# Two-layer hybrid of retention, stick-breaking attention and gated convolution

A Trainium2 kernel in raw Bass, and a series of changes to it. Each change is traced through the code, then its result is given.

A hardware loop runs `DEPTH` layers over 1024 prompt tokens and 32 decode tokens, and inside it every engine walks the same Python list `STEPS` and emits its own share of each step. The tensor engine projects weight blocks into two alternating PSUM ring banks and forms scores, retention and page products; scalar and vector evacuate PSUM, and with pool they gate and split operands into high and low parts. The sync queue loads decay tables, states and cache pages and stores keys, values and states, while the scalar queue loads `w_raw`, one block at a time. Order comes from semaphores wrapped in `Signal`: `mark` records the running count that an event reaches, and `at` returns that count as the threshold of a wait. As an engine may wait for an event that a later block of the source marks, the thresholds come from a `counts` table filled beforehand.

## The inputs

The reference program's inputs, by name, type and shape:

~~~text
x_prompt: float32 [1, 1024, 1024]
x_sample: float32 [8, 4, 1024]
state_ret: float32 [2, 8, 6, 64, 64]
cache_k: float32 [2, 20, 128, 6, 64]
cache_v: float32 [2, 20, 128, 6, 64]
state_conv: float32 [2, 8, 30, 256]
page_table: int32 [8, 2]
norm_pre: float32 [2, 1024]
w_in: float32 [2, 1024, 3840]
ret_gn_w: float32 [2, 384]
sb_bias: float32 [2, 6]
conv_dw_w: float32 [2, 31, 256]
conv_dw_b: float32 [2, 256]
conv_ln_w: float32 [2, 256]
conv_ln_b: float32 [2, 256]
conv_pw_w: float32 [2, 256, 256]
w_out: float32 [2, 1024, 1024]
norm_post: float32 [2, 1024]
~~~

## The kernel

This version passes the check below. Parts that the changes do not touch are left out, as marked.

~~~python
from contextlib import ExitStack
import numpy as np
import concourse.bass as bass
from concourse import mybir
F32 = mybir.dt.float32
F32R = mybir.dt.float32r
BF16 = mybir.dt.bfloat16
I32 = mybir.dt.int32
ALU = mybir.AluOpType
ACT = mybir.ActivationFunctionType
D_MODEL, SEQ, DEPTH = 1024, 1024, 2
DEC_BATCH, DEC_SEQ, PAST_LEN, PAGE = 8, 4, 256, 128
HEAD_DIM, HEADS, CONV_W, CONV_K = 64, 6, 256, 31
N_PAGES = PAST_LEN // PAGE
N_POOL = DEC_BATCH * N_PAGES * 5 // 4
ROPE_BASE, EPS = 10000.0, 1e-6
P = 128
KB = D_MODEL // P
NS = DEC_BATCH * DEC_SEQ
NT = SEQ + NS
CH = 3
CW = NT // CH
QB = SEQ // P
LAST = NT - P
PAIRS = HEADS // 2
CB = CONV_W // P
HIST = CONV_K - 1
PROJ = [
# ... lines 29 to 32 left out
OUT = [("out", f) for f in range(KB)]
BLOCKS = PROJ + OUT
FIRST_COLUMN = {"rq": 0, "rk": 3, "rv": 6, "rg": 9, "sq": 12, "sk": 15, "sv": 18, "sg": 21, "ca": 24, "cb": 26, "cg": 28}
MIX_SLOT = {"r": 0, "s": PAIRS, "c": 2 * PAIRS}
GLU_SLOT = [2, 5]
UNITS = []
# ... lines 39 to 43 left out
NEVER = -(2.0 ** 100)
E_MAX = 2.0 ** 62
EXP_LN = "natural_log_exp_and_others"
C_ID, C_TRI, C_ONE, C_BLK, C_CH, C_ROT, C_CAUSAL, C_CAUSAL9, C_BATCH9, C_EPS = 0, 128, 256, 384, 512, 640, 768, 896, 928, 936
C_NEG = 937
C_ALL = C_NEG + P
D_Q, D_K, D_Q9, D_BOTH9, D_K9, D_STEP, D_STEP9 = 0, 256, 384, 448, 480, 608, 609
D_ALL = 610
V_PRE, V_POST, V_GN, V_BIAS, V_DW, V_DWB, V_LNW, V_LNB, V_PW = 0, 8, 16, 19, 25, 87, 89, 91, 93
V_ALL = 93 + CB * CONV_W
def shape_constants():
# ... lines 55 to 72 left out
    c[:, C_CAUSAL9:C_CAUSAL9 + NS] = own & (row[:, None] <= col[None, :])
    c[:, C_BATCH9:C_BATCH9 + DEC_BATCH] = (row[:, None] >= 0) & (row[:, None] // DEC_SEQ == np.arange(DEC_BATCH)[None, :])
    c[:, C_EPS] = EPS
    c[:, C_NEG:C_NEG + P] = -1.0
    masks = np.zeros((P, P + 2 * NS), f)
    masks[:, :P] = np.where(i[:, None] < i[None, :], 0.0, NEVER)
    ok = own & (row[:, None] < col[None, :])
    ok = np.repeat(ok.reshape(P, DEC_BATCH, 1, DEC_SEQ), 2, axis=2).reshape(P, 2 * NS)
    masks[:, P:] = np.where(ok, 0.0, NEVER)
    inv = np.power(f(ROPE_BASE), (-2.0 * np.arange(half, dtype=f) / HEAD_DIM).astype(f)).astype(f)
# ... lines 83 to 87 left out
        lg = np.log(1.0 - 2.0 ** (-5.0 - (2 * p + i // HEAD_DIM)))[:, None]
        t = np.arange(P)[None, :]
        q = np.exp((t + 1) * lg)
        q9 = np.exp((col[None, :] % DEC_SEQ + 1) * lg)
        for h in range(2):
            mine = i[:, None] // HEAD_DIM == h
            d[p, :, D_Q + h * P:D_Q + (h + 1) * P] = q * mine
            d[p, :, D_Q9 + h * NS:D_Q9 + (h + 1) * NS] = q9 * mine
        d[p, :, D_BOTH9:D_BOTH9 + NS] = q9
        d[p, :, D_K:D_K + P] = np.exp(-(t + 1) * lg) * HEAD_DIM ** -0.5
        d[p, :, D_K9 + P - NS:D_K9 + P] = np.exp(-(col[None, :] % DEC_SEQ + 1) * lg) * HEAD_DIM ** -0.5
        d[p, :, D_STEP] = np.exp(P * lg[:, 0]) * HEAD_DIM
        d[p, :, D_STEP9] = np.exp(DEC_SEQ * lg[:, 0]) * HEAD_DIM
    return c, masks.astype(mybir.dt.np(BF16)), turn, d
class Signal:
    def __init__(self, sem, counts, complete):
        self.sem, self.counts, self.complete, self.n = sem, counts, complete, 0
    def mark(self, event, by=1):
        self.n += by
        self.counts[event] = self.n
        return by
    def alias(self, event):
        self.counts[event] = self.n
    def at(self, event):
        return self.counts[event] if self.complete else 1
def schedule():
    index = {b: n for n, b in enumerate(BLOCKS)}
    def project(name, j):
        return [("proj", index[(name, j)], c) for c in range(CH)]
    def turned(name, p):
        a = project(name, p)
        return [a[0], a[1], ("rot", name, p, 0), a[2], ("rot", name, p, 1), ("rot", name, p, 2)]
    def values(name, p):
        return project(name, p) + [("vtok", name, p, j) for j in range(CH)]
    def retention_blocks(p):
        return turned("rq", p) + turned("rk", p) + values("rv", p)
    def stick_blocks(p):
        return project("sq", p) + project("sk", p) + values("sv", p)
    def retention(p):
        main = [[("att", p, n)] * (n <= QB) + [("ro", p, n - 1)] * (n > 0) for n in range(QB + 2)]
        return main + [[("ds9", p, 0)], [("ds9", p, 1)]]
    def group_norm(p):
        return [("gn_mean", p, 0), ("gn_mean", p, 1), ("gn_var", p, 0), ("gn_mean", p, 2), ("gn_var", p, 1), ("gn_var", p, 2)]
    def cost(step):
        return {"proj": 8, "taps": 2}.get(step[0], 1)
    def between(main, filler, weights=None):
        weights = weights or [1] * len(main)
        whole, out, done, spent, passed = sum(map(cost, filler)), [], 0, 0, 0
        for group, weight in zip(main, weights):
            out += group
            passed += weight
            while done < len(filler) and (spent + cost(filler[done]) / 2) * sum(weights) <= whole * passed:
                spent += cost(filler[done])
                out.append(filler[done])
                done += 1
        return out + filler[done:]
    taps = [("taps", s) for s in range(1, CONV_K)]
    conv_norm = []
    for c in range(CH):
        conv_norm += [("ln_mean", c), ("ln_var", c)]
    conv_norm += [("ln_act", b) for b in range(CB)] + [("pw", c) for c in range(CH)]
    fill = [
        project("ca", 0) + project("cb", 0) + project("ca", 1) + project("cb", 1) + [("glu_rest",)]
        + between([[x] for x in retention_blocks(0)], taps[:10]),
        between([[x] for x in retention_blocks(1)], taps[18:])
        + between(retention(1), group_norm(0) + project("rg", 0) + project("sg", 0)) + group_norm(1) + project("rg", 1),
        between([[x] for x in retention_blocks(2)], conv_norm)
        + between(retention(2), project("cg", 0) + project("cg", 1) + project("sg", 1)) + group_norm(2) + project("rg", 2),
    ]
    ahead = [[], between(retention(0), taps[10:18]), []]
    steps = [("norm", c) for c in range(CH)]
    for p in range(PAIRS):
        steps += between([[x] for x in stick_blocks(p)], ahead[p])
        main, weights = [[("score", p, 0)]], [2]
        for u, (_, _, width) in enumerate(UNITS):
            main.append([("score", p, u + 1)] if u + 1 < len(UNITS) else [])
            main.append([("stop", p, u)])
            main.append([("weigh", p, u)])
            weights += [2 + width / 256] * 3
        n = len(fill[p]) - (6 if p == 0 else 3)
        late = fill[p][n:]
        steps += between(main, fill[p][:n], weights)
        steps += [("sample_z", p)] + late[:2] + [("sample_t", p)] + late[2:3] + [("sample_v", p)] + late[3:]
    steps += project("sg", PAIRS - 1)
    steps += [("split", c) for c in range(CH)]
    for f in range(KB):
        steps += project("out", f)
    steps += [("post", c) for c in range(CH)]
    return steps
def build(nc, io, counts):
    complete = bool(counts)
    STEPS = schedule()
    ctx = ExitStack()
    with ctx:
        def sb(name, shape, dt=F32):
            return ctx.enter_context(nc.sbuf_tensor(name, shape, dt))
        def bank(name):
            return ctx.enter_context(nc.psum_tensor(name, [P, 512], F32))
        sems = []
        def sig(name):
            sems.append(ctx.enter_context(nc.semaphore(name)))
            return Signal(sems[-1], counts.setdefault(name, {}), complete)
        H_hi = sb("H_hi", [P, KB, NT], F32R)
        H_lo = sb("H_lo", [P, KB, NT], F32R)
        MX = sb("MX", [P, KB, NT])
        w_raw = sb("w_raw", [P, KB * P])
        w_hi = sb("w_hi", [P, 2, KB * P], F32R)
        w_lo = sb("w_lo", [P, 2, KB * P], F32R)
        const = sb("const", [P, C_ALL])
        masks = sb("masks_sb", [P, P + 2 * NS], BF16)
        ident_b = sb("ident_b", [P, P], BF16)
        turn = sb("turn_sb", [P, 2, NT])
        decay = sb("decay_sb", [P, D_ALL])
        vec = sb("vec_sb", [P, V_ALL])
        pages = sb("pages", [1, DEC_BATCH * N_PAGES], I32)
        ret_q = sb("ret_q", [P, NT])
        ret_k = sb("ret_k", [P, NT])
# ... lines 205 to 217 left out
        state = sb("state", [P, P])
        state9 = sb("state9", [P, DEC_BATCH, P])
        qd = sb("qd", [P, 2, 2, P])
        kd = sb("kd", [P, 2, P])
# ... lines 222 to 225 left out
        weight = sb("weight", [P, 2, 512])
        v_own = hx[:].rearrange("p a n -> p (a n)")[:, 0:512].rearrange("p (b e) -> p b e", b=DEC_BATCH // 2)
        keep = sb("keep", [P, 512])
        stop9 = sb("stop9", [P, 3, 2 * NS])
        weight9 = stop9
        page = sb("page", [P, DEC_BATCH * N_PAGES, P])
        glu9 = sb("glu9", [P, CB, DEC_BATCH, HIST + DEC_SEQ])
        ring = [bank("ring0"), bank("ring1")]
        Z = [bank(f"Z{i}") for i in range(4)]
        TOT, AV = bank("TOT"), bank("AV")
        def cc(a, n=P):
            return const[:, a:a + n]
        ident, negtri, ones, blk, ch_mean, rotm = (cc(a) for a in (C_ID, C_TRI, C_ONE, C_BLK, C_CH, C_ROT))
        causal, causal9, batch9, eps, negones = cc(C_CAUSAL), cc(C_CAUSAL9, NS), cc(C_BATCH9, DEC_BATCH), cc(C_EPS, 1), cc(C_NEG)
        def vv(a, n=1):
            return vec[:, a:a + n]
        pw = vec[:, V_PW:V_PW + CB * CONV_W].rearrange("p (k n) -> p k n", k=CB)
        def cs(c):
            return slice(c * CW, (c + 1) * CW)
# ... lines 245 to 248 left out
        U = len(UNITS)
        z9 = Z[0][:, 0:6 * NS]
        def of_head(a, h):
            return a.rearrange("p (g h t) -> p g h t", h=2, t=DEC_SEQ)[:, :, h, :]
        s_vec = sig("s_vec")
        s_decay = sig("s_decay")
        s_w = sig("s_w")
        s_state9 = sig("s_state9")
        s_pagek = sig("s_pagek")
# ... lines 258 to 261 left out
        s_stout = sig("s_stout")
        s_vout = sig("s_vout")
        s_whi = sig("s_whi")
        s_wlo = sig("s_wlo")
        s_full = sig("s_full")
        s_sqa = sig("s_sqa")
# ... lines 268 to 306 left out
        s_load = ctx.enter_context(nc.semaphore("s_load"))
        s_zero = ctx.enter_context(nc.semaphore("s_zero"))
        s_keep = ctx.enter_context(nc.semaphore("s_keep"))
        s_chunk = [ctx.enter_context(nc.semaphore(f"s_chunk{c}")) for c in range(CH)]
        s_first_square = ctx.enter_context(nc.semaphore("s_first_square"))
        s_first_sum = ctx.enter_context(nc.semaphore("s_first_sum"))
        with nc.Block() as block:
            @block.sync
            def _(sp):
                for c in range(CH):
                    sp.dma_start(MX[:, :, cs(c)], io["xT"][:, :, cs(c)]).then_inc(s_chunk[c], 16)
                sp.dma_start(const[:], io["const"]).then_inc(s_load, 16)
                sp.dma_start(masks[:], io["masks"]).then_inc(s_load, 16)
                sp.dma_start(turn[:], io["turn"]).then_inc(s_load, 16)
                sp.dma_start(pages[:], io["page_table"]).then_inc(s_load, 16)
                sp.dma_start(io["yT"], io["xT"]).then_inc(s_keep, 16)
                sp.wait_ge(s_load, 16 * 4)
                sp.wait_ge(s_keep, 16)
            @block.scalar
            def _(act):
                nc.scalar.preload_act_table_set(EXP_LN)
                for n in range(CH * KB):
                    c, k = divmod(n, KB)
                    if k == 0:
                        act.wait_ge(s_chunk[c], 16)
                    if n >= 2:
                        act.wait_ge(s_first_sum, n - 1)
                    nc.scalar.activation(squares[:, n % 2, :], xs[k][:, cs(c)], ACT.Square).then_inc(s_first_square, 1)
            @block.vector
            def _(dve):
                nc.vector.memset(sb_q[:], 0.0).then_inc(s_zero, 1)
                for n in range(CH * KB):
                    c, k = divmod(n, KB)
                    s = squares[:, n % 2, :]
                    dve.wait_ge(s_first_square, n + 1)
                    if k == 0:
                        nc.vector.tensor_copy(xsq[:, c, :], s).then_inc(s_first_sum, 1)
                    else:
                        dve.wait_ge(s_first_sum, n)
                        nc.vector.tensor_tensor(xsq[:, c, :], xsq[:, c, :], s, ALU.add).then_inc(s_first_sum, 1)
                dve.wait_ge(s_load, 16 * 4)
                nc.vector.tensor_copy(ident_b[:], ident).then_inc(s_zero, 1)
                dve.wait_ge(s_zero, 2)
                dve.wait_ge(s_first_sum, CH * KB)
        loop = ExitStack()
        l = loop.enter_context(nc.Fori(0, DEPTH))
        def of_layer(name, *more):
            a = io[name][bass.ds(l, 1)]
            names = "abcdef"[:len(a.shape) - 1]
            a = a.rearrange(f"z {' '.join(names)} -> (z {names[0]}) {' '.join(names[1:])}")
            for i in more:
                a = a[i]
            return a
        jobs = {}
        for step in STEPS:
            if step[0] in ("norm", "proj", "rot", "vtok", "att", "ro", "ds9", "gn_mean", "gn_var", "ln_mean", "ln_var", "post"):
                jobs[step] = len(jobs)
            if step[0] == "pw":
                for b in range(CB):
                    jobs[("pw", b, step[1])] = len(jobs)
        in_order = list(jobs)
        def in_ring(job):
            return ring[jobs[job] % 2][:, 0:CW]
        def bank_of(job):
            return ring[jobs[job] % 2]
        def scores_of(p, n, w):
            return bank_of(("att", p, n))[:, 0:2 * P].rearrange("p (h w) -> p h w", h=2)[:, :, 0:w]
        def turned_keys(p, n):
            return bank_of(("att", p, n))[:, 2 * P:3 * P]
        def outputs_of(p, n):
            return bank_of(("ro", p, n))[:, 0:P]
        def increment(p, n):
            return bank_of(("ro", p, n))[:, P:2 * P]
        def drained(job):
            kind = job[0]
            if kind == "norm":
                s = s_ln
            elif kind == "proj":
                name = BLOCKS[job[1]][0]
                s = {"sq": s_q, "rg": s_gate, "sg": s_gate, "cg": s_gate, "out": s_sqo}.get(name, s_copy)
            elif kind == "rot":
                s = s_rotb
# ... lines 389 to 401 left out
        def job_of(name, j, c):
            return ("proj", BLOCKS.index((name, j)), c)
        rot_uses = [s for s in STEPS if s[0] == "rot"]
        sq_uses, root_uses, gate_uses = [], [], []
        for step in STEPS:
            if step[0] == "gn_mean":
                sq_uses += [("gn_var", step[1], step[2])]
            if step[0] == "ln_mean":
                sq_uses += [("ln_var", step[1], b) for b in range(CB)]
            if step[0] in ("norm", "gn_var", "ln_var", "post"):
                root_uses.append(step)
            if step[0] == "proj" and BLOCKS[step[1]][0] in ("cb", "rg", "sg", "cg") and step[2] == CH - 1:
                gate_uses.append(BLOCKS[step[1]])
            if step[0] == "ln_act":
                gate_uses.append(step)
        v_uses = [s for s in STEPS if s[0] == "vtok" and s[3] == CH - 1]
        layer = ExitStack()
        block = layer.enter_context(nc.Block())
        @block.sync
        def _(sp):
            def load_pair(p):
                if p > 0:
                    sp.wait_ge(s_st.sem, s_st.at((p - 1, QB, 1)))
                    sp.wait_ge(s_dec.sem, s_dec.at((p - 1, QB)))
                    sp.wait_ge(s_stout.sem, s_stout.at(p - 1))
                sp.dma_start(decay[:], io["decay"][p]).then_inc(s_decay.sem, s_decay.mark(p, 16))
                sp.dma_start(state9[:], of_layer("state_ret", p)).then_inc(s_state9.sem, s_state9.mark(p, 16))
            def load_pages(p, name, s):
                for i in range(DEC_BATCH * N_PAGES):
                    a = io[name][bass.ds(l, 1), bass.ds(page_ids[i], 1), p]
                    sp.dma_start(page[:, i, :], a.rearrange("z y p n -> (z y p) n")).then_inc(s.sem, s.mark(p, 16))
            def store_y(m):
                c, k = divmod(m, KB)
                sp.wait_ge(s_new.sem, s_new.at(m))
                sp.dma_start(io["yT"][:, k, cs(c)], MX[:, k, cs(c)]).then_inc(s_out.sem, s_out.mark("all", 16))
            sp.dma_start(vec[:], of_layer("vec")).then_inc(s_vec.sem, s_vec.mark("vec", 16))
            load_pair(0)
            page_ids = [sp.value_load(pages[0:1, i:i + 1], min_val=0, max_val=N_POOL - 1) for i in range(DEC_BATCH * N_PAGES)]
            sp.dma_start(glu9[:, :, :, 0:HIST], of_layer("state_conv")).then_inc(s_hist.sem, s_hist.mark("hist", 16))
            load_pages(0, "cache_k", s_pagek)
            for step in STEPS:
                kind = step[0]
                if kind == "glu_rest":
                    sp.wait_ge(s_glu.sem, s_glu.at("rest"))
                    sp.wait_ge(s_hist.sem, s_hist.at("hist"))
                    for b in range(CB):
                        sp.dma_start(of_layer("conv_p")[:, b], glu[b][:, SEQ - HIST:SEQ]).then_inc(s_out.sem, s_out.mark("conv", 16))
                    sp.dma_start(of_layer("conv_s"), glu9[:, :, :, DEC_SEQ:]).then_inc(s_out.sem, s_out.mark("conv", 16))
                elif kind == "vtok" and step[1] == "sv" and step[3] == 0:
                    p = step[2]
                    sp.wait_ge(s_copy.sem, s_copy.at(job_of("sv", p, CH - 1)))
                    sp.dma_start(of_layer("k_rows", p), sb_k[:]).then_inc(s_vout.sem, s_vout.mark(p, 16))
                    sp.dma_start(of_layer("v_rows", p), v_rows[:]).then_inc(s_vout.sem, s_vout.mark(p, 16))
                elif kind == "ds9" and step[2] == 1:
                    p = step[1]
                    sp.wait_ge(s_st.sem, s_st.at((p, QB, 1)))
                    sp.dma_start(of_layer("state_p", p), state[:]).then_inc(s_stout.sem, s_stout.mark(p, 16))
                    sp.dma_start(of_layer("state_s", p), state9[:]).then_inc(s_stout.sem, s_stout.mark(p, 16))
                    if p < PAIRS - 1:
                        load_pair(p + 1)
                elif kind == "sample_z":
                    sp.wait_ge(s_z.sem, s_z.at((step[1], "sample")))
                    load_pages(step[1], "cache_v", s_pagev)
                elif kind == "sample_v" and step[1] < PAIRS - 1:
                    sp.wait_ge(s_av.sem, s_av.at((step[1], "sample")))
                    load_pages(step[1] + 1, "cache_k", s_pagek)
                elif kind == "post":
                    for k in range(KB):
# ... lines 470 to 472 left out
                        else:
                            sp.wait_ge(s_ds.sem, s_ds.at((PAIRS - 1, QB, 1)))
                        sp.dma_start(hx[:, n % 2, :], io["yT"][:, k, cs(step[1])]).then_inc(
                            s_x[n % 2].sem, s_x[n % 2].mark(n, 16))
                        if n >= 1:
# ... lines 478 to 480 left out
            sp.wait_ge(s_stout.sem, s_stout.at(PAIRS - 1))
            sp.wait_ge(s_vout.sem, s_vout.at(PAIRS - 1))
        @block.tensor
        def _(pe):
            def claim(job):
                if jobs[job] >= 2:
                    pe.wait_ge(*drained(in_order[jobs[job] - 2]))
            for step in STEPS:
                kind = step[0]
                if kind == "norm":
                    claim(step)
                    nc.tensor.matmul(in_ring(step), ones, xsq[:, step[1], :], start=True, stop=True).then_inc(
                        s_full.sem, s_full.mark(step))
                elif kind == "proj":
                    i, c = step[1:]
                    claim(step)
                    if c == 0:
                        pe.wait_ge(s_wlo.sem, s_wlo.at(i))
                    if i == 0 or i == len(PROJ):
                        src = "norm" if i == 0 else "split"
                        pe.wait_ge(s_hlo.sem, s_hlo.at((src, c, KB - 1)))
# ... lines 502 to 532 left out
                elif kind == "ro":
# ... lines 534 to 549 left out
                    if n == QB:
                        pe.wait_ge(s_state9.sem, s_state9.at(p))
                        for b in range(DEC_BATCH):
                            q = slice(b * DEC_SEQ, (b + 1) * DEC_SEQ)
                            last = nc.tensor.matmul(out[:, q], state9[:, b, :], qd9[:, q], start=False,
                                                    stop=(b == DEC_BATCH - 1), skip_group_check=True)
                    last.then_inc(s_ro.sem, s_ro.mark((p, n)))
                    if n < QB:
# ... lines 558 to 599 left out
                elif kind == "score":
                    p, u = step[1:]
                    kb, q0, n = UNITS[u]
                    for h in range(2):
                        if u >= 2:
                            pe.wait_ge(s_a.sem, s_a.at((p, u - 2, h)))
                        elif h == 0 and u == 0:
                            if p > 0:
                                pe.wait_ge(s_a.sem, s_a.at((p - 1, "sample")))
# ... lines 609 to 648 left out
                elif kind == "sample_z":
                    p = step[1]
                    w = 2 * NS
                    zs = z9.rearrange("p (g b n) -> p g b n", g=3, b=DEC_BATCH)
                    q9 = sb_q[:, :, SEQ:NT].rearrange("p h (b t) -> p b h t", b=DEC_BATCH)
                    pe.wait_ge(s_a.sem, s_a.at((p, U - 1, 1)))
                    pe.wait_ge(s_pagek.sem, s_pagek.at(p))
                    nc.tensor.matmul(z9[:, 2 * w:3 * w], sb_k[:, LAST:NT], q9, start=True, stop=False, skip_group_check=True)
                    nc.tensor.matmul(z9[:, 2 * w:3 * w], ident_b[:], masks[:, P:P + w], start=False, stop=False, skip_group_check=True)
                    for b in range(DEC_BATCH):
                        for g in range(N_PAGES):
                            last = nc.tensor.matmul(zs[:, g, b], page[:, b * N_PAGES + g, :], q9[:, b], start=False,
                                                    stop=False, skip_group_check=True)
                    last.then_inc(s_z.sem, s_z.mark((p, "sample")))
# ... lines 663 to 671 left out
                elif kind == "sample_v":
# ... lines 673 to 676 left out
                    pe.wait_ge(s_o.sem, s_o.at((p, U - 1)))
                    nc.tensor.matmul(AV[:, 0:w], sb_v[:, QB, :], weight9[:, 2, :], start=True, stop=False, skip_group_check=True)
                    for b in range(DEC_BATCH):
                        for g in range(N_PAGES):
                            q = slice(b * 2 * DEC_SEQ, (b + 1) * 2 * DEC_SEQ)
                            last = nc.tensor.matmul(AV[:, q], page[:, b * N_PAGES + g, :], weight9[:, g, q],
                                                    start=False, stop=(b == DEC_BATCH - 1 and g == N_PAGES - 1), skip_group_check=True)
                    last.then_inc(s_av.sem, s_av.mark((p, "sample")))
                elif kind == "post":
                    claim(step)
                    pe.wait_ge(s_mid.sem, s_mid.at(("sum", KB - 1, step[1])))
                    nc.tensor.matmul(in_ring(step), ones, sumsq[:, step[1], :], start=True, stop=True).then_inc(
                        s_full.sem, s_full.mark(step))
        @block.scalar
        def _(act):
            def load_weights(i):
                if i < len(BLOCKS):
                    if i > 0:
                        act.wait_ge(s_wlo.sem, s_wlo.at(i - 1))
                    act.dma_start(w_raw[:], of_layer("w", i)).then_inc(s_w.sem, s_w.mark(i, 16))
            def weights_hi(i):
                if i < len(BLOCKS):
                    act.wait_ge(s_w.sem, s_w.at(i))
                    if i >= 2:
                        act.wait_ge(s_full.sem, s_full.at(("proj", i - 2, CH - 1)))
                    nc.scalar.activation(w_hi[:, i % 2, :], w_raw[:], ACT.Copy).then_inc(s_whi.sem, s_whi.mark(i))
            def root(src, scale, use):
                n = root_uses.index(use)
                if n >= 1:
                    old = root_uses[n - 1]
                    if old[0] == "norm":
                        act.wait_ge(s_hx.sem, s_hx.at((old[1], KB - 1)))
                    elif old[0] == "post":
                        act.wait_ge(s_scaled.sem, s_scaled.at((old[1], KB - 1)))
                    else:
# ... lines 712 to 716 left out
            def square(src, use):
                n = sq_uses.index(use)
                if n >= 2:
                    old = sq_uses[n - 2]
                    act.wait_ge(s_full.sem, s_full.at(old if old[0] == "gn_var" else old[:2]))
                nc.scalar.activation(squares[:, n % 2, :], src, ACT.Square).then_inc(s_sqa.sem, s_sqa.mark(use))
            def gate_free(use):
                n = gate_uses.index(use)
                if n >= 1:
                    old = gate_uses[n - 1]
                    s = s_mid if old[0] == "ln_act" else (s_glu if old[0] == "cb" else s_mix)
                    act.wait_ge(s.sem, s.at(old))
            def sigmoid(src, use, **affine):
                nc.scalar.activation(gate[:], src, ACT.Sigmoid, **affine).then_inc(s_sig.sem, s_sig.mark(use))
                nc.scalar.preload_act_table_set(EXP_LN)
            def exp_scores(p, u):
                kb, q0, n = UNITS[u]
                if u >= 2:
                    act.wait_ge(s_za.sem, s_za.at((p, u - 2, 1)))
                    if UNITS[u - 2][0] > 0:
                        act.wait_ge(s_tot.sem, s_tot.at((p, u - 2)))
                elif p > 0:
                    act.wait_ge(s_tot.sem, s_tot.at((p - 1, U - 1)))
                for h in range(2):
                    act.wait_ge(s_z.sem, s_z.at((p, u, h)))
                    nc.scalar.activation(stop[:, (2 * u + h) % 4, 0:n], Z[2 * (u % 2) + h][:, 0:n], ACT.Exp,
                                         bias=vv(V_BIAS + 2 * p + h)).then_inc(s_e.sem, s_e.mark((p, u, h)))
            def ln_scores(p, u):
                n = UNITS[u][2]
                for h in range(2):
                    s = stop[:, (2 * u + h) % 4, 0:n]
                    act.wait_ge(s_min.sem, s_min.at((p, u, h)))
                    nc.scalar.activation(s, s, ACT.Ln, bias=1.0).then_inc(s_l.sem, s_l.mark((p, u, h)))
            load_weights(0)
            act.wait_ge(s_vec.sem, s_vec.at("vec"))
            weights_hi(0)
            load_weights(1)
            for step in STEPS:
                kind = step[0]
                if kind == "norm":
                    c = step[1]
                    act.wait_ge(s_full.sem, s_full.at(step))
                    root(in_ring(step), 1.0 / D_MODEL, step)
                    for k in range(KB):
                        act.wait_ge(s_hx.sem, s_hx.at((c, k)))
                        nc.scalar.activation(H_hi[:, k, cs(c)], hx[:, k % 2, :], ACT.Copy).then_inc(
                            s_hhi.sem, s_hhi.mark(("norm", c, k)))
                elif kind == "proj":
                    i, c = step[1:]
                    name, j = BLOCKS[i]
                    if c == 0:
                        weights_hi(i + 1)
                    elif c == 2:
                        load_weights(i + 2)
                    act.wait_ge(s_full.sem, s_full.at(step))
                    src = in_ring(step)
                    if name in ("rq", "rk"):
                        n = rot_uses.index(("rot", name, j, c))
                        if n >= 2:
                            act.wait_ge(s_rope.sem, s_rope.at(rot_uses[n - 2]))
                        nc.scalar.activation(raw_rot[:, n % 2, :], src, ACT.Copy).then_inc(s_copy.sem, s_copy.mark(step))
                    elif name in ("rv", "sv"):
                        n = v_uses.index(("vtok", name, j, CH - 1))
                        if c == 0 and n > 0:
                            act.wait_ge(s_full.sem, s_full.at(v_uses[n - 1]))
                            if name == "rv":
                                act.wait_ge(s_vout.sem, s_vout.at(j))
                        nc.scalar.activation(v_rows[:, cs(c)], src, ACT.Copy).then_inc(s_copy.sem, s_copy.mark(step))
                    elif name == "sk":
                        if j > 0 and c == 0:
                            act.wait_ge(s_z.sem, s_z.at((j - 1, "sample")))
                            act.wait_ge(s_vout.sem, s_vout.at(j - 1))
                        nc.scalar.activation(sb_k[:, cs(c)], src, ACT.Copy).then_inc(s_copy.sem, s_copy.mark(step))
                    elif name == "ca":
                        act.wait_ge(s_hx.sem, s_hx.at((CH - 1, KB - 1)))
                        nc.scalar.activation(glu[j][:, cs(c)], src, ACT.Copy).then_inc(s_copy.sem, s_copy.mark(step))
                    elif name in ("cb", "rg", "sg", "cg"):
                        if c == 0:
                            gate_free((name, j))
                        nc.scalar.activation(gate[:, cs(c)], src, ACT.Copy).then_inc(s_copy.sem, s_copy.mark(step))
                        if c == CH - 1:
                            act.wait_ge(s_copy.sem, s_copy.at(step))
# ... lines 799 to 808 left out
                elif kind == "vtok":
                    _, name, p, j = step
                    if p > 0 and j == 0:
                        if name == "rv":
                            act.wait_ge(s_ds.sem, s_ds.at((p - 1, QB, 1)))
# ... lines 814 to 886 left out
                elif kind in ("sample_z", "sample_t"):
                    p = step[1]
                    name, to, ready, done = ("e", stop9, s_z, s_e) if kind == "sample_z" else ("a", weight9, s_za, s_a)
                    act.wait_ge(ready.sem, ready.at((p, "sample")))
                    if p > 0 and name == "e":
                        act.wait_ge(s_av.sem, s_av.at((p - 1, "sample")))
                    for h in range(2):
# ... lines 894 to 920 left out
        def _(dve):
            def softplus(p, u):
                n = UNITS[u][2]
                for h in range(2):
                    s = stop[:, (2 * u + h) % 4, 0:n]
                    dve.wait_ge(s_l.sem, s_l.at((p, u, h)))
                    nc.vector.scalar_tensor_tensor(out=s, in0=Z[2 * (u % 2) + h][:, 0:n], scalar=vv(V_BIAS + 2 * p + h), in1=s,
                                                   op0=ALU.add, op1=ALU.max).then_inc(s_sp.sem, s_sp.mark((p, u, h)))
            dve.wait_ge(s_vec.sem, s_vec.at("vec"))
            for step in STEPS:
                kind = step[0]
                if kind == "norm":
                    c = step[1]
                    dve.wait_ge(s_rstd.sem, s_rstd.at(step))
                    for k in range(KB + 1):
# ... lines 936 to 943 left out
                        if k > 0:
                            m = k - 1
                            dve.wait_ge(s_hhi.sem, s_hhi.at(("norm", c, m)))
                            nc.vector.tensor_tensor(H_lo[:, m, cs(c)], hx[:, m % 2, :], H_hi[:, m, cs(c)].bitcast(F32),
                                                    ALU.subtract).then_inc(s_hlo.sem, s_hlo.mark(("norm", c, m)))
                elif kind == "proj":
                    i, c = step[1:]
                    name, j = BLOCKS[i]
                    src = in_ring(step)
                    if name == "sq":
                        if j > 0 and c == 0:
                            dve.wait_ge(s_z.sem, s_z.at((j - 1, "sample")))
                        dve.wait_ge(s_full.sem, s_full.at(step))
# ... lines 957 to 959 left out
                        last.then_inc(s_q.sem, s_q.mark(step))
                    elif name == "cb" and c == CH - 1:
                        dve.wait_ge(s_sig.sem, s_sig.at((name, j)))
                        nc.vector.tensor_tensor(glu[j], glu[j], gate[:], ALU.mult).then_inc(s_glu.sem, s_glu.mark((name, j)))
# ... lines 964 to 982 left out
                    elif name == "out":
                        dve.wait_ge(s_sqo.sem, s_sqo.at(step))
                        s = squares[:, (3 * j + c) % 2, :]
                        if j == 0:
                            dve.wait_ge(s_z.sem, s_z.at((PAIRS - 1, "sample")))
                            dve.wait_ge(s_vout.sem, s_vout.at(PAIRS - 1))
                            nc.vector.tensor_copy(sumsq[:, c, :], s).then_inc(s_mid.sem, s_mid.mark(("sum", j, c)))
                        else:
# ... lines 991 to 993 left out
                elif kind == "rot":
# ... lines 995 to 1000 left out
                    dve.wait_ge(s_rotb.sem, s_rotb.at(step))
                    if p > 0 and c == 0:
                        dve.wait_ge(s_dec.sem, s_dec.at((p - 1, QB)))
                    to = ret_q if name == "rq" else ret_k
                    nc.vector.tensor_tensor(to[:, cs(c)], rot_a[:, n % 2, :], raw_rot[:, n % 2, :], ALU.add).then_inc(
                        s_rope.sem, s_rope.mark(step))
                elif kind == "glu_rest":
                    dve.wait_ge(s_glu.sem, s_glu.at(("cb", CB - 1)))
                    for b in range(CB):
                        last = nc.vector.tensor_copy(glu9[:, b, :, HIST:], glu[b][:, SEQ:NT].rearrange("p (b t) -> p b t", b=DEC_BATCH))
                    last.then_inc(s_glu.sem, s_glu.mark("rest"))
                    dve.wait_ge(s_glu.sem, s_glu.at("rest"))
# ... lines 1013 to 1168 left out
        def _(pool):
            def weights_lo(i):
                if i < len(BLOCKS):
                    pool.wait_ge(s_whi.sem, s_whi.at(i))
                    if i >= 2:
                        pool.wait_ge(s_full.sem, s_full.at(("proj", i - 2, CH - 1)))
                    nc.gpsimd.tensor_tensor(w_lo[:, i % 2, :], w_raw[:], w_hi[:, i % 2, :].bitcast(F32), ALU.subtract).then_inc(
                        s_wlo.sem, s_wlo.mark(i))
            def decays(p, n):
# ... lines 1178 to 1251 left out
def kernel(x_prompt, x_sample, state_ret, cache_k, cache_v, state_conv, page_table,
# ... lines 1253 to 1256 left out
    L, B, D = DEPTH, DEC_BATCH, HEAD_DIM
# ... lines 1258 to 1261 left out
    def by_partition(a):
        return a.reshape(L, -1, P).transpose(0, 2, 1)
# ... lines 1264 to 1296 left out
    def assemble(counts):
        nc = bacc.Bacc("TRN2", target_bir_lowering=False, num_devices=1, dynamic_dma_scratch_size=1024)
        io = {k: nc.dram_tensor(f"in_{k}", v.shape, mybir.dt.from_np(v.dtype), kind="ExternalInput").ap() for k, v in ins.items()}
        io |= {k: nc.dram_tensor(f"out_{k}", v, F32, kind="ExternalOutput").ap() for k, v in outs.items()}
        build(nc, io, counts)
        return nc
# ... lines 1303 to 1313 left out
    def rows(a):
        a = a.transpose(0, 3, 1, 2).reshape(L, NT, HEADS, D)
        return a[:, :SEQ].reshape(L, 1, SEQ, HEADS, D), a[:, SEQ:].reshape(L, B, DEC_SEQ, HEADS, D)
# ... lines 1317 to 1322 left out
~~~

## The check

Each version is built for the chip and then run in the instruction-level simulator with its race detector on. The run must end, and the outputs must be finite and agree with the reference within bounds. A version can fail by a data race (a PSUM bank conflict among them), a semaphore race, a deadlock, NaN or inf, wrong values, a read of memory that it has not written, or a refusal by the build. The simulator fills memory that was never written with NaN and refuses most reads of bytes that still belong to an earlier tile.

## Change 1, to the kernel above

~~~diff
--- before.py
+++ after.py
@@ -100,8 +100,8 @@
         d[p, :, D_STEP9] = np.exp(DEC_SEQ * lg[:, 0]) * HEAD_DIM
     return c, masks.astype(mybir.dt.np(BF16)), turn, d
 class Signal:
-    def __init__(self, sem, counts, complete):
-        self.sem, self.counts, self.complete, self.n = sem, counts, complete, 0
+    def __init__(self, sem, counts):
+        self.sem, self.counts, self.n = sem, counts, 0
     def mark(self, event, by=1):
         self.n += by
         self.counts[event] = self.n
@@ -109,7 +109,7 @@
     def alias(self, event):
         self.counts[event] = self.n
     def at(self, event):
-        return self.counts[event] if self.complete else 1
+        return self.counts.get(event, 1)
 def schedule():
     index = {b: n for n, b in enumerate(BLOCKS)}
     def project(name, j):
@@ -175,7 +175,6 @@
     steps += [("post", c) for c in range(CH)]
     return steps
 def build(nc, io, counts):
-    complete = bool(counts)
     STEPS = schedule()
     ctx = ExitStack()
     with ctx:
@@ -186,7 +185,7 @@
         sems = []
         def sig(name):
             sems.append(ctx.enter_context(nc.semaphore(name)))
-            return Signal(sems[-1], counts.setdefault(name, {}), complete)
+            return Signal(sems[-1], counts.setdefault(name, {}))
         H_hi = sb("H_hi", [P, KB, NT], F32R)
         H_lo = sb("H_lo", [P, KB, NT], F32R)
         MX = sb("MX", [P, KB, NT])
@@ -428,7 +427,8 @@
                 sp.dma_start(state9[:], of_layer("state_ret", p)).then_inc(s_state9.sem, s_state9.mark(p, 16))
             def load_pages(p, name, s):
                 for i in range(DEC_BATCH * N_PAGES):
-                    a = io[name][bass.ds(l, 1), bass.ds(page_ids[i], 1), p]
+                    at = sp.value_load(pages[0:1, i:i + 1], min_val=0, max_val=N_POOL - 1)
+                    a = io[name][bass.ds(l, 1), bass.ds(at, 1), p]
                     sp.dma_start(page[:, i, :], a.rearrange("z y p n -> (z y p) n")).then_inc(s.sem, s.mark(p, 16))
             def store_y(m):
                 c, k = divmod(m, KB)
@@ -436,7 +436,6 @@
                 sp.dma_start(io["yT"][:, k, cs(c)], MX[:, k, cs(c)]).then_inc(s_out.sem, s_out.mark("all", 16))
             sp.dma_start(vec[:], of_layer("vec")).then_inc(s_vec.sem, s_vec.mark("vec", 16))
             load_pair(0)
-            page_ids = [sp.value_load(pages[0:1, i:i + 1], min_val=0, max_val=N_POOL - 1) for i in range(DEC_BATCH * N_PAGES)]
             sp.dma_start(glu9[:, :, :, 0:HIST], of_layer("state_conv")).then_inc(s_hist.sem, s_hist.mark("hist", 16))
             load_pages(0, "cache_k", s_pagek)
             for step in STEPS:
~~~

The change makes `Signal.at` return any recorded count and 1 otherwise, dropping the `complete` flag, and has `load_pages` read each page id just before its DMA instead of once into `page_ids`. Two things are to be checked: whether every `at` in the final build returns the count its event reaches, and whether each `page` DMA uses the id that its own `value_load` read from `pages`.

`mark` still writes `self.counts[event] = self.n`, and `counts.setdefault(name, {})` keeps each table in the dictionary handed to `build`. The sync block asks for `s_copy.at(...)` before the scalar block, further down, marks any copy, so real thresholds come from a table that an earlier build filled. In the kernel above `complete` stood for that case, and `self.counts[event]` found every event there, or a KeyError would have ended the build. The diff edits no event and no increment, so `self.counts.get(event, 1)` finds the same keys: 32 for `s_vout.at(0)`, 256 for `s_pagek.at(0)`. The default 1 is left to the build that fills the tables.

`pages` is one of the four loads covered by `sp.wait_ge(s_load, 16 * 4)`, which sync passes before the loop; the diff adds only reads of it. In `load_pages` each turn binds `at`, places it in `bass.ds(at, 1)` and issues that DMA before the next `value_load`. Sync handles these in program order, so slot `page[:, i, :]` is filled from id `i`, and one id is live where sixteen were.

Verdict: it passes the check.

Result: the version passed the check.

## Change 2, on top of change 1

~~~diff
--- before.py
+++ after.py
@@ -175,6 +175,7 @@
     steps += [("post", c) for c in range(CH)]
     return steps
 def build(nc, io, counts):
+    complete = bool(counts)
     STEPS = schedule()
     ctx = ExitStack()
     with ctx:
@@ -779,7 +780,7 @@
                         if c == 0 and n > 0:
                             act.wait_ge(s_full.sem, s_full.at(v_uses[n - 1]))
                             if name == "rv":
-                                act.wait_ge(s_vout.sem, s_vout.at(j))
+                                act.wait_ge(s_vout.sem, s_vout.at(j - 1))
                         nc.scalar.activation(v_rows[:, cs(c)], src, ACT.Copy).then_inc(s_copy.sem, s_copy.mark(step))
                     elif name == "sk":
                         if j > 0 and c == 0:
~~~

The change restores an assignment to `complete` in `build` and makes the scalar engine's wait before the "rv" copy into `v_rows` name `s_vout.at(j - 1)` instead of `s_vout.at(j)`. Two things are to be checked: whether pair `j`'s store from `v_rows` has finished reading before that copy overwrites it, and whether `s_vout.at(-1)` gives a sufficient threshold at `j` equal to 0.

In `STEPS`, `stick_blocks(p)` stands before `fill[p]`, so the step `("vtok", "sv", j, 0)`, at which sync issues pair `j`'s stores, comes before the "rv" step whose copy refills `v_rows`. Each pair has two stores, from `sb_k` and from `v_rows`, and each adds 16, so `s_vout` is recorded as 32, 64 and 96. At `j` equal to 1 the new wait asks for 32, which pair 0's stores alone supply. `s_full.at(v_uses[n - 1])` speaks of the tensor engine's use, not of the store.

At `j` equal to 0, `v_uses` begins with the "sv" use, so `n` is 1 and the wait is issued. Event -1 is never marked, and `self.counts.get(event, 1)` gives 1. Both stores go out with no wait between them. The Trainium skill (DMA: Bandwidth & Descriptors) says that only a full 16 means a transfer has landed and that DMAs in flight on one semaphore can fill each other's counts. Either store can raise `s_vout` to 1, so the copy may overwrite `v_rows[:, cs(0)]` while it is being stored. This wait precedes pair 1's; the restored `complete` is read by nothing.

Verdict: it fails with a semaphore race.

Result: the version failed with a semaphore race.

~~~text
SemaphoreRace: Activation (I-6781) waits for semaphore $111 s_vout >= 1, which can be met by SP (I-503) (incremented it to 16) and also by SP (I-504) (incremented it to 32): on hardware the wait may pass after either.
~~~

## Change 3, on top of change 1

~~~diff
--- before.py
+++ after.py
@@ -129,7 +129,7 @@
     def group_norm(p):
         return [("gn_mean", p, 0), ("gn_mean", p, 1), ("gn_var", p, 0), ("gn_mean", p, 2), ("gn_var", p, 1), ("gn_var", p, 2)]
     def cost(step):
-        return {"proj": 8, "taps": 2}.get(step[0], 1)
+        return {"proj": 8, "taps": 0}.get(step[0], 1)
     def between(main, filler, weights=None):
         weights = weights or [1] * len(main)
         whole, out, done, spent, passed = sum(map(cost, filler)), [], 0, 0, 0
@@ -418,6 +418,11 @@
         block = layer.enter_context(nc.Block())
         @block.sync
         def _(sp):
+            def load_weights(i):
+                if i < len(BLOCKS):
+                    if i > 0:
+                        sp.wait_ge(s_wlo.sem, s_wlo.at(i - 1))
+                    sp.dma_start(w_raw[:], of_layer("w", i)).then_inc(s_w.sem, s_w.mark(i, 16))
             def load_pair(p):
                 if p > 0:
                     sp.wait_ge(s_st.sem, s_st.at((p - 1, QB, 1)))
@@ -435,12 +440,15 @@
                 sp.wait_ge(s_new.sem, s_new.at(m))
                 sp.dma_start(io["yT"][:, k, cs(c)], MX[:, k, cs(c)]).then_inc(s_out.sem, s_out.mark("all", 16))
             sp.dma_start(vec[:], of_layer("vec")).then_inc(s_vec.sem, s_vec.mark("vec", 16))
+            load_weights(0)
             load_pair(0)
             sp.dma_start(glu9[:, :, :, 0:HIST], of_layer("state_conv")).then_inc(s_hist.sem, s_hist.mark("hist", 16))
             load_pages(0, "cache_k", s_pagek)
             for step in STEPS:
                 kind = step[0]
-                if kind == "glu_rest":
+                if kind == "proj" and step[2] == 0:
+                    load_weights(step[1] + 1)
+                elif kind == "glu_rest":
                     sp.wait_ge(s_glu.sem, s_glu.at("rest"))
                     sp.wait_ge(s_hist.sem, s_hist.at("hist"))
                     for b in range(CB):
@@ -688,11 +696,6 @@
                         s_full.sem, s_full.mark(step))
         @block.scalar
         def _(act):
-            def load_weights(i):
-                if i < len(BLOCKS):
-                    if i > 0:
-                        act.wait_ge(s_wlo.sem, s_wlo.at(i - 1))
-                    act.dma_start(w_raw[:], of_layer("w", i)).then_inc(s_w.sem, s_w.mark(i, 16))
             def weights_hi(i):
                 if i < len(BLOCKS):
                     act.wait_ge(s_w.sem, s_w.at(i))
@@ -746,10 +749,8 @@
                     s = stop[:, (2 * u + h) % 4, 0:n]
                     act.wait_ge(s_min.sem, s_min.at((p, u, h)))
                     nc.scalar.activation(s, s, ACT.Ln, bias=1.0).then_inc(s_l.sem, s_l.mark((p, u, h)))
-            load_weights(0)
             act.wait_ge(s_vec.sem, s_vec.at("vec"))
             weights_hi(0)
-            load_weights(1)
             for step in STEPS:
                 kind = step[0]
                 if kind == "norm":
@@ -765,8 +766,6 @@
                     name, j = BLOCKS[i]
                     if c == 0:
                         weights_hi(i + 1)
-                    elif c == 2:
-                        load_weights(i + 2)
                     act.wait_ge(s_full.sem, s_full.at(step))
                     src = in_ring(step)
                     if name in ("rq", "rk"):
@@ -779,7 +778,7 @@
                         if c == 0 and n > 0:
                             act.wait_ge(s_full.sem, s_full.at(v_uses[n - 1]))
                             if name == "rv":
-                                act.wait_ge(s_vout.sem, s_vout.at(j))
+                                act.wait_ge(s_vout.sem, s_vout.at(j - 1))
                         nc.scalar.activation(v_rows[:, cs(c)], src, ACT.Copy).then_inc(s_copy.sem, s_copy.mark(step))
                     elif name == "sk":
                         if j > 0 and c == 0:
~~~

The change moves the `w_raw` loads from the scalar queue to the sync queue, sets the cost of "taps" to 0 and makes the "rv" wait name `s_vout.at(j - 1)`. Two things are to be checked: whether pair `j`'s store from `v_rows` is ordered before the "rv" copy, and whether sync's `s_wlo` waits, in the new step order, form no cycle with other engines' waits.

On the "rv" step with `c == 0` and block index i, scalar calls `weights_hi(i + 1)`, which waits `s_w.at(i + 1)`, before it copies. Sync issues load i + 1 at that same step, behind pair `j`'s two stores, since `stick_blocks(p)` precedes `fill[p]`. The load spans 128 partitions, hence all 16 engines. The Trainium skill (DMA: Bandwidth & Descriptors) states that each engine consumes a ring in order and that a semaphore increment lands after all earlier writes of that engine. Load i + 2 needs `s_wlo.at(i + 1)`, so it cannot fill the count early. A full count therefore proves both stores and their increments landed: `s_vout` stands at 32(j + 1), and thresholds 1, 32 and 64 are already met.

Sync's `s_wlo.at(i)` needs `weights_lo(i)`, which needs `s_whi.at(i)` and block i - 2's matmuls. `weights_hi(i)` belongs to scalar's step for block i - 1 and needs load i and block i - 2. Every link points to an earlier block, down to load 0, which waits for nothing, and scalar used to wait for `s_wlo.at(i)` at an earlier step, `c == 2` of block i - 1. Among sync's waits between loads, those on `s_copy`, `s_glu`, `s_z` and `s_av` name events that are marked at the same step or an earlier one. The taps move, but `between` preserves the order inside each list, so the circle never closes.

Verdict: it passes the check.

Result: the version passed the check.

## Change 4, on top of change 3

~~~diff
--- before.py
+++ after.py
@@ -446,9 +446,7 @@
             load_pages(0, "cache_k", s_pagek)
             for step in STEPS:
                 kind = step[0]
-                if kind == "proj" and step[2] == 0:
-                    load_weights(step[1] + 1)
-                elif kind == "glu_rest":
+                if kind == "glu_rest":
                     sp.wait_ge(s_glu.sem, s_glu.at("rest"))
                     sp.wait_ge(s_hist.sem, s_hist.at("hist"))
                     for b in range(CB):
@@ -696,6 +694,11 @@
                         s_full.sem, s_full.mark(step))
         @block.scalar
         def _(act):
+            def load_weights(i):
+                if i < len(BLOCKS):
+                    if i > 0:
+                        act.wait_ge(s_wlo.sem, s_wlo.at(i - 1))
+                    act.dma_start(w_raw[:], of_layer("w", i)).then_inc(s_w.sem, s_w.mark(i, 16))
             def weights_hi(i):
                 if i < len(BLOCKS):
                     act.wait_ge(s_w.sem, s_w.at(i))
~~~

The change removes the `load_weights(step[1] + 1)` call from the sync engine's step loop and defines a `load_weights` function in the scalar block. Two things are to be checked: whether `w_raw` receives every weight block after block 0 before `weights_hi` reads it, and whether `s_w.at(i)` in `weights_hi` returns a count that only block `i`'s load can reach.

Sync still calls `load_weights(0)`, but its loop call is gone, and the scalar block only defines a function of that name. `w_raw` keeps block 0, and `weights_hi(1)` onward copy block 0's weights again. Those wrong values can show only when the outputs are compared.

`s_w` is marked for event 0 alone, at 16. For every later block `s_w.at(i)` falls to the default 1, which the semaphore has already passed, so these waits order nothing.

In the version it starts from, those loads also covered another wait. `s_vout.at(j - 1)` at `j` equal to 0 names event -1, so scalar waits for 1 before the "rv" copy. At `("vtok", "sv", 0, 0)` sync issues two stores back to back, each adding 16. Load i + 1 used to follow them on sync's ring over 16 engines, and by the Trainium skill (DMA: Bandwidth & Descriptors) its increments land after each engine's earlier writes. Without it either store can supply the 1. The copy may start on the `k_rows` store's increment while `v_rows` is still being read, in the first layer, before any output is compared.

Verdict: it fails with a semaphore race.

Result: the version failed with a semaphore race.

~~~text
SemaphoreRace: Activation (I-6734) waits for semaphore $111 s_vout >= 1, which can be met by SP (I-508) (incremented it to 16) and also by SP (I-509) (incremented it to 32): on hardware the wait may pass after either.
~~~
